# A change to a kernel

A Trainium2 kernel in Tile. Each change is traced through the code before it is run; then its result is given, and at the end why.

## The inputs

From the reference program:

~~~python
D_MODEL = 1024
BATCH = 1
SEQ = 128
DEPTH = 2
DEC_BATCH = 1
DEC_SEQ = 512
PAST_LEN = 128
GRID_W = 64
N_MIXERS = 2
N_ATTN_LAYERS = (DEPTH + 1) // 2
N_REC_LAYERS = DEPTH // 2
N_HEADS = 16
N_KV_HEADS = 4
HEAD_DIM = D_MODEL // N_HEADS
AXIS_DIM = HEAD_DIM // 2
ATTN_WIDTH = N_HEADS * HEAD_DIM
KV_WIDTH = N_KV_HEADS * HEAD_DIM
Q_BLOCK = 128
ROPE_THETA = 10000.0
REC_EXPAND = 128
N_REC_HEADS = D_MODEL // REC_EXPAND
REC_DK = REC_EXPAND
REC_DV = D_MODEL // N_REC_HEADS
REC_KEY_WIDTH = N_REC_HEADS * REC_DK
REC_VAL_WIDTH = N_REC_HEADS * REC_DV
CHUNK = 16
NORM_EPS = 1e-6
LN_EPS = 1e-5
DEEPNORM_ALPHA = (2.0 * DEPTH) ** 0.25
DEEPNORM_BETA = (8.0 * DEPTH) ** -0.25
kernel_name = "hybrid_gqa_hgrn2_diffusion_step"
_drawn_inputs = setup_inputs
def setup_inputs(seed: int = 0) -> dict:
    key = jax.random.key(seed)
    ks = jax.random.split(key, 20)
    f32 = jnp.float32
    attn_in_w = 2 * ATTN_WIDTH + 2 * KV_WIDTH
    rec_in_w = 3 * REC_KEY_WIDTH + 2 * REC_VAL_WIDTH
    return {
        'x_prompt': jax.random.normal(ks[0], (BATCH, SEQ, D_MODEL), f32),
        'x_sample': jax.random.normal(ks[1], (DEC_BATCH, DEC_SEQ, D_MODEL), f32),
        'cache_k': jax.random.normal(ks[2], (DEC_BATCH, N_ATTN_LAYERS, PAST_LEN, N_KV_HEADS, HEAD_DIM), f32),
        'cache_v': jax.random.normal(ks[3], (DEC_BATCH, N_ATTN_LAYERS, PAST_LEN, N_KV_HEADS, HEAD_DIM), f32),
        'state_rec': 0.5 * jax.random.normal(ks[4], (DEC_BATCH, N_REC_LAYERS, 2, N_REC_HEADS, REC_DK, REC_DV), f32),
        'c': jax.random.normal(ks[5], (DEC_BATCH, D_MODEL), f32),
        'c_ctx': jax.random.normal(ks[6], (D_MODEL,), f32),
        'ada_w': 0.3 * D_MODEL ** -0.5 * jax.random.normal(ks[7], (DEPTH, D_MODEL, 3 * D_MODEL), f32),
        'ada_b': 0.02 * jax.random.normal(ks[8], (DEPTH, 3 * D_MODEL), f32),
        'attn_w_in': D_MODEL ** -0.5 * jax.random.normal(ks[9], (N_ATTN_LAYERS, D_MODEL, attn_in_w), f32),
        'attn_q_gain': 1.0 + 0.05 * jax.random.normal(ks[10], (N_ATTN_LAYERS, HEAD_DIM), f32),
        'attn_k_gain': 1.0 + 0.05 * jax.random.normal(ks[11], (N_ATTN_LAYERS, HEAD_DIM), f32),
        'attn_w_out': DEEPNORM_BETA * ATTN_WIDTH ** -0.5 * jax.random.normal(ks[12], (N_ATTN_LAYERS, ATTN_WIDTH, D_MODEL), f32),
        'rec_w_in': D_MODEL ** -0.5 * jax.random.normal(ks[13], (N_REC_LAYERS, D_MODEL, rec_in_w), f32),
        'rec_lower_bounds': 0.1 * jax.random.normal(ks[14], (DEPTH, 2, REC_KEY_WIDTH), f32),
        'rec_norm_gain': 1.0 + 0.05 * jax.random.normal(ks[15], (N_REC_LAYERS, REC_DV), f32),
        'rec_w_out': DEEPNORM_BETA * REC_VAL_WIDTH ** -0.5 * jax.random.normal(ks[16], (N_REC_LAYERS, REC_VAL_WIDTH, D_MODEL), f32),
        'ln_gain': 1.0 + 0.05 * jax.random.normal(ks[17], (DEPTH, D_MODEL), f32),
        'ln_bias': 0.02 * jax.random.normal(ks[18], (DEPTH, D_MODEL), f32),
    }
def setup_inputs(seed=0):
    import zlib
    import numpy as np
    out = dict(_drawn_inputs(seed))
    spreads = {}
    factors = {'cache_k': 8.0,
     'cache_v': 8.0,
     'state_rec': 8.0,
     'attn_q_gain': 8.0,
     'attn_w_out': 5.79,
     'rec_norm_gain': 28.04}
    for name, (base, spread) in spreads.items():
        noise = np.random.default_rng([zlib.crc32(name.encode()), seed]).standard_normal(out[name].shape)
        drawn = base * np.exp(spread * noise) if base else spread * noise
        out[name] = jnp.asarray(drawn.astype(out[name].dtype))
    for name, factor in factors.items():
        out[name] = (out[name] * factor).astype(out[name].dtype)
    return out
~~~

## The kernel

This version passes the check below. Parts that the changes do not touch are left out, as marked.

~~~python
import math
from collections import deque
from contextlib import ExitStack, nullcontext
import numpy as np
import concourse.bass as bass
import concourse.tile as tile
from concourse import mybir
from concourse._compat import with_exitstack
F32 = mybir.dt.float32
F32R = mybir.dt.float32r
U8 = mybir.dt.uint8
AF = mybir.ActivationFunctionType
ALU = mybir.AluOpType
AX = mybir.AxisListType
P = 128
# ... lines 16 to 51 left out
class Side:
    def __init__(self, *items):
        self.items = list(items)
    def step(self):
        while self.items:
            ready = self.items[0][2:]
            if ready and not ready[0]():
                return False
            try:
                next(self.items[0][1])
                return True
            except StopIteration:
                self.items.pop(0)
        return False
    def until(self, name):
        while any(i[0] == name for i in self.items):
            assert self.step()
    def finish(self):
        while self.step():
            pass
def weave(main, side, ratio):
    acc = 0.0
    for _ in main:
        acc += ratio() if callable(ratio) else ratio
        while acc >= 1.0:
            acc -= 1.0
            side.step()
class Lane:
    def __init__(self):
        self.t, self.due, self.gens = 0.0, 0.0, deque()
    def add(self, gen):
        self.gens.append([gen, self.t])
    def step(self):
        gen, start = self.gens[0]
        gap = next(gen, None)
        if gap is None:
            self.gens.popleft()
            self.due = self.t
        elif start is None:
            self.due = max(self.due, self.t - SLIP) + gap
        else:
            self.due = max(self.t, start + gap)
            self.gens[0][1] = None
    def advance(self, dt):
        self.t += dt
        while self.gens and self.t >= self.due:
            self.step()
    def finish(self, left=0):
        while len(self.gens) > left:
            self.step()
def drain(gen):
    for _ in gen:
        pass
@with_exitstack
def hybrid_step(ctx: ExitStack, tc: tile.TileContext, a: dict, o: dict):
    nc = tc.nc
    PSUM = bass.MemoryType.PSUM
    def pool(name, bufs, **kw):
        return tc.tile_pool(name=name, bufs=bufs, **kw)
    const = ctx.enter_context(pool("const", 1))
    tiny = ctx.enter_context(pool("tiny", 4))
# ... lines 113 to 134 stand in the diff
    nc.scalar.dma_start(small, a["small"])
    sel = small[:, 16:18]
    adab = view(small, 18, [[3 * KT, 2], [KT, 3], [1, KT]])
    sil = const.tile([P, KT, 32], F32, name="sil")
    nc.vector.memset(sil, 0.0)
    warm = const.tile([P, 1], F32, name="warm")
    nc.scalar.activation(warm, sil[:, 0, 31:32], AF.Silu)
    nc.scalar.activation(sil[:, :, 0:2], view(small, 0, [[2, KT], [1, 2]]), AF.Silu)
    ident = const.tile([P, P], F32, name="ident")
    nc.vector.tensor_scalar(adab[:, :, 1, :], adab[:, :, 1, :], 1.0, None, ALU.add)
    identr = const.tile([P, P], F32R, name="identr")
    eps = const.tile([P, 1], F32, name="eps")
    nc.vector.memset(eps, NORM_EPS)
    mhalf = const.tile([P, NKV * TT], F32, name="mhalf")
    nc.vector.memset(mhalf, -0.5)
    gcol = [const.tile([P, 2 * KT], F32, name=f"gcol{i}") for i in range(2)]
    gated = [dram.tile([1, 2 * D], F32, name=f"gated{i}") for i in range(2)]
    shsc = [const.tile([P, 2, KT, 2], F32, name=f"shsc{i}") for i in range(2)]
    def rsqrt(out, in_, scale, eps):
        n = in_.shape[-1]
        t = tiny.tile([P, NKV * TT], F32, tag="rs", name="rs_t")
        nc.vector.tensor_scalar(t[:, :n], in_, scale, eps, ALU.mult, ALU.add)
        nc.gpsimd.tensor_tensor(out, t[:, :n], mhalf[:, :n], ALU.pow)
    ahead = deque()
    order = deque()
    def load(dst, src):
        ins = nc.sync.dma_start(dst, src)
        if len(order) >= len(rest) - 8:
            tc.keep_in_program_order(ins)
    def load_parts(dst, src, n):
        w = dst.shape[-1] // n
        for i in range(n):
            load(dst[:, i * w:(i + 1) * w], src[:, i * w:(i + 1) * w])
    def pump():
        while order:
# ... lines 170 to 182 left out
            ahead.append((src, raw))
# ... lines 184 to 197 left out
    def wtile(shape, dt, tag, name):
        ring = rings[turn[tag] % len(rings)]
        turn[tag] += 1
        return ring.tile(shape, dt, tag=tag, name=name)
    class Weights:
        def __init__(self, name, c, engs=None):
            self.h, self.l = [], []
            for i in range(2):
                hi = wtile([P, 1024], F32R, tag="whi", name="whi")
                lo = wtile([P, 1024], F32R, tag="wlo", name="wlo")
                split_piece(hi, lo, (name, c, i), engs and engs[i])
                self.h.append(hi[:].rearrange("p (k n) -> p k n", k=4))
                self.l.append(lo[:].rearrange("p (k n) -> p k n", k=4))
# ... lines 211 to 214 left out
    def take(src):
        pump()
        got, raw = ahead.popleft()
        assert got == src, (got, src)
        return raw
    rowp = ctx.enter_context(pool("rowp", 2))
    def ada_part(ps, i, raw, first=0, queued=False):
        for q in range(4):
            ins = nc.tensor.matmul(ps[32 * q:32 * q + 32, :CW], sil[:, 4 * i + q, :], raw[:, q * CW:(q + 1) * CW],
                                   start=(i == first), stop=(i != first))
            if queued and q == 0:
                tc.keep_in_program_order(ins)
        pump()
    def ada_mms(ps, layer, c, i):
        ada_part(ps, i, take((f"ada_w{layer}", c, i)))
    def ada_whole(ps, c):
        raw = take(("ada_w0", c))
        for i in range(2):
            ada_part(ps, i, raw[:, i * 1024:(i + 1) * 1024], 0, True)
    def ada_row(ps):
        row = rowp.tile([P, CW], F32, tag="row", name="row")
        nc.vector.tensor_copy(row, ps[:, :CW])
        return row
    def ada_out(layer, c, row):
        part, c4 = divmod(c, 4)
        lead = layer == 0 and part < 2
        ps = bank1("adaps2")
        for j in range(2):
            ins = nc.tensor.matmul(ps[:, 2 * j:2 * j + 2], row[:, j * P:(j + 1) * P], sel, start=True, stop=True)
            if lead and j == 0:
                tc.keep_in_program_order(ins)
        src = ps[:, :4].rearrange("p (a b) -> p a b", a=2)
        first = layer * 3 * KT + (c if lead else part * KT + 2 * c4)
        bias = view(small, 18 + first, [[KT if lead else 1, 2], [0, 2]])
        if lead:
            nc.vector.tensor_tensor(shsc[0][:, :, c, :], src, bias, ALU.add)
            return None
        if part < 2:
            nc.vector.tensor_tensor(shsc[layer][:, part, 2 * c4:2 * c4 + 2, :], src, bias, ALU.add)
            return None
        nc.vector.tensor_tensor(view(gcol[layer], 2 * c4, [[1, 2], [KT, 2]]), src, bias, ALU.add)
        return (lambda: gate_row(layer)) if c4 == 3 else None
# ... lines 257 to 264 left out
    def ada_gen(chunks):
        todo, last = None, None
        for l, c in chunks:
            ps = bank1("adaps")
            both = [take((f"ada_w{l}", c, i)) for i in range(2)]
            for i in (1, 0):
                ada_part(ps, i, both[i], 1)
            yield
            if last:
                last()
            last = todo and ada_out(*todo)
            yield
            todo = (l, c, ada_row(ps))
        if last:
            last()
        if todo:
            last = ada_out(*todo)
            yield
            if last:
                last()
                yield
# ... lines 286 to 307 left out
    PIECES = [(nh, i) for nh in range(2) for i in range(4)]
    OUT1 = [(nh, i) for i in range(4) for nh in range(2)]
    ADA = [(0, 8 + i) for i in range(4)] + [(1, i) for i in range(12)]
    ADA_AT = (0,) + ADA_CUT + (len(ADA),)
    ADA_B = [ADA[ADA_AT[n]:ADA_AT[n + 1]] for n in range(4)]
    def ada_pieces(part):
        return [p for l, c in part for p in pieces(f"ada_w{l}", c)]
    FIRST = set()
    for c in (0, 6, 7, 8, 9):
        order.extend(pieces("attn_w_in", c))
    for c in range(3):
        order.extend(pieces("attn_w_in", c + 1))
        order.extend(ada_pieces(ADA_B[c]))
    order.extend(("attn_w_out",) + p for p in PIECES[:2])
    order.extend(ada_pieces(ADA_B[3]))
    order.extend(("attn_w_out",) + p for p in PIECES[2:])
    order.extend(("rec_w_in", h, i) for h in range(RH) for i in range(5))
    order.extend(("rec_w_out", nh, i) for nh, i in OUT1)
    src = ("rec_w_out",) + OUT1[0]
    order.remove(src)
    order.insert(order.index(("rec_w_in", RH - 1, 3)), src)
    rest = list(order)
    gate = [None, None]
    left = ctx.enter_context(ExitStack())
    right = ctx.enter_context(ExitStack())
    def lpool(name, bufs):
        return left.enter_context(pool(name, bufs))
    def rpool(name, bufs):
        return right.enter_context(pool(name, bufs, side="right"))
    hp = lpool("hp", 1)
    hhi = hp.tile([P, KT, NT], F32R, tag="hhi", name="hhi")
    hlo = hp.tile([P, KT, NT], F32R, tag="hlo", name="hlo")
    gsp = lpool("gsp", 1)
    h32 = gsp.tile([P, KT, NT], F32, tag="gs", name="h32")
    gate[0] = gsp.tile([P, 2, D], F32, tag="gate", name="gate0")
    qtab = rpool("qtab", 1)
    cosq = qtab.tile([P, TS, HD], F32, name="cosq")
    sinq = qtab.tile([P, TS, HD], F32, name="sinq")
    gains = qtab.tile([P, 2, HD], F32, name="gains")
    qg, kg = gains[:, 0], gains[:, 1]
    r0 = ExitStack()
    raw0 = r0.enter_context(pool("raw0", 2, side="right"))
    pq = ExitStack()
    prep = pq.enter_context(pool("prep", 1))
# ... lines 352 to 358 stand in the diff
    def bank_any(name):
        if not pop:
            return bank1(name)[:]
        n = spin[0] % 6
        spin[0] += 1
        if n < 2:
            return bank2(name)[:, 0, :]
        return pop[0].tile([P, 512], F32, tag="po", name=name)[:] if n == 2 else bank1(name)[:]
    rtab = wa.enter_context(pool("rtab", 1))
    wpa = wa.enter_context(pool("wpa", 2))
    rings[:] = [wpb, wpa]
    cosk = rtab.tile([P, TS, HD], F32, name="cosk")
    sink = rtab.tile([P, TS, HD], F32, name="sink")
    with pool("xin", 1) as xin:
        idle = xin.tile([P, P], F32, name="idle")
        nc.gpsimd.memset(idle, 0.0)
        rope = xin.tile([P, 2, TS, HD], F32, name="rope")
        ck = prep.tile([P, CW], F32, tag="ck", name="ck")
        order.clear()
        lead = []
        for ft in range(KT):
            lead.append(("ada_w0", ft))
            if ft % 2 == 0 and ft:
                lead.append(("attn_kv", 0, ft // 2))
            lead.append(("load", h32[:, ft, :], a["xT"][:, ft, :]))
            if ft == 0:
                lead.append(("attn_kv", 0, 0))
            lead += {5: [("load", rope, a["rope"]), ("load", gains, a["gains"]), ("load", ident, a["ident"])],
                     6: [("load", ck, a["cache_k"])]}.get(ft, [])
        FIRST = {src for src in lead if src[0] != "load"}
        order.extend(lead + rest)
        def tables():
            nc.vector.tensor_copy(identr, ident)
            nc.vector.tensor_scalar(qg, qg, 1.0 / math.sqrt(HD), None, ALU.mult)
            for t, r, g in ((cosq, 0, qg), (sinq, 1, qg), (cosk, 0, kg), (sink, 1, kg)):
# ... lines 394 to 401 left out
        ps_idle = bank1("idle")
# ... lines 403 to 409 left out
        def kv_tiles():
            hi = wtile([P, 1024], F32R, tag="whi", name="kvhi")
            lo = wtile([P, 1024], F32R, tag="wlo", name="kvlo")
            wkv.append((hi, lo))
# ... lines 414 to 417 left out
        def lead_in_tile():
            pin = tc.keep_in_program_order
            hi, lo = kv_tiles()
            raw = take(("attn_kv", 0, 0))
# ... lines 422 to 458 left out
        for ft in range(KT):
            if ft == 1:
                kv_mms(0, range(3))
            ps = bank1("adaps")
# ... lines 463 to 465 left out
            row = ada_row(ps)
# ... lines 467 to 472 left out
            ada_out(0, ft, row)
# ... lines 474 to 487 left out
    r0.close()
# ... lines 489 to 510 left out
    def rms_apply(ps, n, rstd, off=0):
# ... lines 512 to 568 left out
            c0 = (tt0 + i) * P
            nc.scalar.copy(X[:, :, c0:c0 + P], pt[:].rearrange("p (a b) -> p a b", a=4))
        return back
    def tok_unit(w, tt0, n, name):
        ps = bank1(name)
        for i in range(n):
            yield from tok_gen(ps[:, i * CW:(i + 1) * CW], w, tt0 + i, hhi, hlo)
        return ps
    def q_gen(c, X):
        w = Weights("attn_w_in", c, (nc.vector, nc.vector))
        yield
        yield
        pend = None
        for tt0, n in UNITS:
            ps = yield from tok_unit(w, tt0, n, "qmm")
            rstd = rms_stat(ps, n)
            yield
            if pend:
                for i in range(pend[1]):
                    pend[0](i)
                    yield
            else:
                yield
            yield
            qn = rms_apply(ps, n, rstd)
            r = rope_apply(qn, tt0, n, cosq, sinq, qg)
            yield
            pend = (q_split(r, tt0, n, c % 2, X, bank1), n)
        yield
        yield
        yield
        for i in range(pend[1]):
            pend[0](i)
            yield
    xq = [rpool("xq0", 1)]
# ... lines 604 to 611 stand in the diff
        ws = {0: first_w}
        def settle():
            while backs:
                backs.popleft()()
        rk = rtab.tile([P, NKV * TT], F32, name="rk")
        def k_stats():
            ss = rtab.tile([P, NKV * TT], F32, name="ssk")
            for tt0, m in UNITS:
                t = kr[tt0] = rtab.tile([P, m * CW], F32, tag=f"kr{tt0}", name="kr")
                for i in range(m):
                    nc.scalar.activation(t[:, i * CW:(i + 1) * CW], acc[tt0 + i][:, :CW], AF.Square)
                nc.vector.tensor_reduce(ss[:, NKV * tt0:NKV * (tt0 + m)], t[:].rearrange("p (h d) -> p h d", d=HD), AX.X, ALU.add)
            rsqrt(rk, ss, 1.0 / HD, NORM_EPS)
        def k_norm():
            for tt0, m in UNITS:
                for i in range(m):
                    tt = tt0 + i
                    nc.vector.tensor_tensor(view(kr[tt0], i * CW, [[HD, NKV], [1, HD]]),
                                            acc[tt][:, :CW].rearrange("p (h d) -> p h d", d=HD),
                                            view(rk, NKV * tt, [[1, NKV], [0, HD]]), ALU.mult)
        def k_rope(n):
            tt0, m = UNITS[n]
            rope_apply(kr[tt0], tt0, m, cosk, sink, kg, kr[tt0])
            if tt0 == TS:
                nc.gpsimd.dma_start(o["new_k"], kr[tt0])
        def k_split(n):
            tt0, m = UNITS[n]
            backs.append(split_k(kr[tt0], m, P * (tt0 + 1)))
        def v_job(tt):
            (nc.scalar.copy, nc.vector.tensor_copy)[tt % 2](vv[:, tt + 1, :], acc[tt][:, CW:])
            if tt == TS:
                nc.gpsimd.dma_start(o["new_v"], vv[:, tt + 1, :])
        rq = rtab.tile([P, NKV * TT], F32, name="rq")
        def q_stats():
            ss = rtab.tile([P, NKV * TT], F32, name="ssq")
# ... lines 647 to 649 left out
        def q_job(n):
# ... lines 651 to 653 left out
            backs.append(lambda: [back(i) for i in range(m)])
        nc.gpsimd.dma_start(vv[:, 0, :], a["cache_v"])
        ws[6] = Weights("attn_w_in", 6, LEAD_LO)
        w = ws.pop(0)
        q0, kr = [], {}
        for n, (tt0, m) in enumerate(UNITS):
# ... lines 660 to 662 left out
            q0.append(ps)
# ... lines 664 to 673 left out
        later = [lambda n=n: q_job(n) for n in range(3)] + [lambda: backs.append(split_k(ck, 1, 0))]
        later += [lambda n=n: k_split(n) for n in range(3)]
        step = 0
        for ch in range(6, 10):
            if ch < 9:
                ws[ch + 1] = Weights("attn_w_in", ch + 1, LEAD_LO)
            w = ws.pop(ch)
            for mt in range(2):
                for j, (t0, t1) in enumerate(HALVES):
# ... lines 683 to 686 left out
                    if step % 2 or not later:
                        settle()
                    if step % 2 and later:
                        later.pop(0)()
# ... lines 691 to 699 left out
    later = []
    def defer(n, fn):
        if n == 0:
            fn()
        else:
            later.append([n, fn])
    def tick():
        due = [f for f in later if f[0] <= 1]
        later[:] = [f for f in later if f[0] > 1]
        for f in later:
            f[0] -= 1
        for _, fn in due:
            fn()
# ... lines 713 to 722 left out
    def prob_tile(name):
        ring = [p for p, n in probs for _ in range(n)]
        nprob[0] += 1
        p = ring[nprob[0] % len(ring)]
        return p.tile([P, NT], F32, tag="p", name=name, bufs=dict(probs)[p])
    def prompt_unit(c):
        st = {}
        def front():
            X = Xs[c]
            psc = bank2("pscp")
# ... lines 733 to 736 left out
            p = st["p"] = prob_tile("pp")
# ... lines 738 to 750 left out
        def trans():
            pt = bank1("ptp")
            for h in range(4):
                s = (h % 2 * 2 + h // 2) * P
                nc.tensor.transpose(pt[:, s:s + P], st["p"][:, h * P:(h + 1) * P], ident)
            st["s"] = keep_pt(pt, 512, nc.scalar.copy)
        def apply():
            pot = pop[0].tile([P, 512], F32, tag="po", name="potp")
            av_mms(pot, 5, c, [st["s"][:, j * CW:(j + 1) * CW] for j in range(2)], True, True)
            av_out(pot, gs[:, 2 * c:2 * c + 2, 512:])
        return c, [front], [trans, lambda: None], apply
    live = {}
    front_of = [0]
    back_of = [0]
    def sample_unit(c, h, qh):
        j = h % 2
        ps, pts = {}, {}
        def front(i):
            sc = bank2("sc")
# ... lines 770 to 781 left out
        def trans(k0, m):
            pt = bank1("pt")
# ... lines 784 to 790 left out
        def pair():
            mine = {k: live.pop(k) for k in list(live)}
            def apply():
                pot = pop[0].tile([P, 512], F32, tag="po", name="pot")
# ... lines 795 to 801 left out
    def att_gen(side):
        units = []
        for c in range(4):
            units.append(prompt_unit(c))
            units += [sample_unit(c, 2 * pr + j, qh) for pr in range(2) for qh in range(2) for j in range(2)]
        AHEAD = 2
        def fronts(u):
            if u >= len(units):
                return []
            c, fr = units[u][:2]
            front_of[0] = c
            side.until(f"q{c}")
            return list(fr)
        def run(f):
            f()
            tick()
        for u in range(AHEAD):
            for f in fronts(u):
                run(f)
                yield
        pending = []
        def flush():
            while pending:
                run(pending.pop(0))
                yield
        for u, (c, _, back, end) in enumerate(units):
            fr = fronts(u + AHEAD)
            for n, b in enumerate(back):
                run(b)
                yield
                if n == 1:
                    yield from flush()
                if n and fr:
                    run(fr.pop(0))
                    yield
            for f in fr:
                run(f)
                yield
# ... lines 840 to 848 stand in the diff
    wa.close()
    rings[:] = [wpb]
    sm = rpool("sm", 4)
    probs.append((sm, 4))
    xq.append(rpool("xq1", 1))
    lbr = const.tile([P, 2, 2, RH], F32, name="lbr")
    tc.keep_in_program_order(nc.scalar.dma_start(lbr, a["lb"]))
    lbt = const.tile([P, 2, RH], F32, name="lbt")
    omlb = const.tile([P, 2, RH], F32, name="omlb")
    mx = const.tile([P, 2, RH], F32, name="mx")
    nc.vector.tensor_tensor(mx, lbr[:, 0], lbr[:, 1], ALU.max)
    for i in range(2):
        nc.vector.tensor_tensor(lbr[:, i], lbr[:, i], mx, ALU.subtract)
    nc.scalar.activation(lbr, lbr, AF.Exp)
    nc.vector.tensor_tensor(mx, lbr[:, 0], lbr[:, 1], ALU.add)
    nc.vector.reciprocal(mx, mx)
    for i in range(2):
        nc.vector.tensor_tensor(lbr[:, i], lbr[:, i], mx, ALU.mult)
    nc.vector.tensor_tensor(lbt, lbr[:, 0], lbr[:, 1], ALU.add)
    nc.vector.tensor_tensor(lbt, lbt, lbr[:, 0], ALU.subtract)
    nc.vector.tensor_scalar(omlb, lbt, -1.0, 1.0, ALU.mult, ALU.add)
    wo = {}
    def wo_gen(layer, pieces, wpool):
        for nh, i in pieces:
            hi = wpool.tile([P, 1024], F32R, tag=f"wohi{nh}{i}", name="wohi")
            lo = wpool.tile([P, 1024], F32R, tag=f"wolo{nh}{i}", name="wolo")
            wo[nh, i] = tuple(t[:].rearrange("p (k n) -> p k n", k=2) for t in (hi, lo))
            split_piece(hi, lo, ("attn_w_out" if layer == 0 else "rec_w_out", nh, i), nc.vector)
            yield
    def split_act(dst_hi, dst_lo, src, eng=None):
        nc.scalar.copy(dst_hi, src)
        (eng or nc.vector).tensor_tensor(dst_lo, src, dst_hi.bitcast(F32), ALU.subtract)
    def split_gs(ks):
        for k in ks:
            split_act(hhi[:, k, :], hlo[:, k, :], gs[:, k, :])
            yield
    ws = ExitStack()
    woa, wr = [], []
    def prefetch_gen():
        wb.close()
        pq.close()
        wr.append(lpool("wr", 2))
        woa.append(ws.enter_context(pool("woa", 1)))
        yield from wo_gen(0, PIECES[:2], woa[0])
    def q_next(c):
        Xs[c] = xq[c % 2].tile([P, 4, NT], F32R, tag="X", name=f"X{c}")
        yield from q_gen(c, Xs[c])
    def mixed(q, ada):
        owed = 0.0
        for _ in q:
            yield
            owed += MIX
            while owed >= 1.0:
                owed -= 1.0
                if next(ada, True) is None:
                    yield
        yield from ada
    for c in range(1, 4):
        side.items.append((f"q{c}", mixed(q_next(c), ada_gen(ADA_B[c - 1])), lambda c=c: front_of[0] >= c - 1))
    side.items.append(("w", prefetch_gen()))
    def last_gen(ada):
        splits = split_gs(range(6))
        for n, _ in enumerate(ada):
            yield
# ... lines 913 to 927 stand in the diff
    lnp = cs.enter_context(pool("lnp", 1, side="right"))
    wob = cs.enter_context(pool("wob", 1, side="right"))
    def out_mms(ps, tt, nh, ghi, glo, ks=range(KT), cols=slice(0, 512), queued=False):
        t = slice(tt * P, (tt + 1) * P)
        for k in ks:
            hi, lo = (w[:, k % 2, cols] for w in wo[nh, k // 2])
            ins = nc.tensor.matmul(ps, ghi[:, k, t], hi, start=(k == 0), stop=False)
            if queued and k == ks[0]:
                tc.keep_in_program_order(ins)
            nc.tensor.matmul(ps, ghi[:, k, t], lo, start=False, stop=False)
            nc.tensor.matmul(ps, glo[:, k, t], hi, start=False, stop=(k == KT - 1))
    class Norm:
        def __init__(self, layer, tt, ps=None, parts=2):
            self.layer, self.tt, self.w = layer, tt, D // parts
            self.two_pass = layer == 1 and tt < TS
            if layer == 0:
                ps = bank2("outp")
            self.ps = ps and [ps[:, nh, :] for nh in range(2)]
            if layer == 0:
                self.x = lnp.tile([P, D], F32, tag="x", name="x", bufs=2)
                nc.gpsimd.dma_start(self.x, xd[tt])
            else:
                self.x = resid.pop(tt)
            self.y = lnp.tile([P, D], F32, tag="y", name="y", bufs=2)
            self.st = tiny.tile([P, parts, 6], F32, tag=f"st{parts}", name="st")
        def part(self, n, ps):
            s = slice(n * self.w, (n + 1) * self.w)
            y = self.y[:, s]
            g = gate[self.layer][:, 1 if self.tt == TS else 0, s]
            nc.vector.tensor_tensor(y, ps, g, ALU.mult)
            nc.vector.scalar_tensor_tensor(y, self.x[:, s], ALPHA, y, ALU.mult, ALU.add)
            if not self.two_pass:
                nc.vector.bn_stats(self.st[:, n, :], y)
        def finish(self):
# ... lines 962 to 967 left out
            nc.vector.bn_aggr(mv, self.st[:].rearrange("p a b -> p (a b)"))
            rsqrt(rstd, mv[:, 1:2], 1.0, LN_EPS)
            for nh in range(2):
                s = slice(nh * 512, (nh + 1) * 512)
                if self.layer == 0:
                    nc.vector.tensor_scalar(y[:, s], y[:, s], mv[:, 0:1], rstd, ALU.subtract, ALU.mult)
                else:
                    nc.vector.scalar_tensor_tensor(x[:, s], y[:, s], mv[:, 0:1], lng[:, s], ALU.subtract, ALU.mult)
                    nc.vector.scalar_tensor_tensor(x[:, s], x[:, s], rstd, lnb[:, s], ALU.mult, ALU.add)
                    (nc.sync, nc.scalar)[nh].dma_start(yd[self.tt][:, s], x[:, s])
# ... lines 978 to 1000 left out
    def h1_tile(tt, y):
        s = 1 if tt == TS else 0
        pt = bank2("h1t")
# ... lines 1004 to 1006 left out
        for nh in range(2):
            h = lnp.tile([P, 512], F32, tag="h", name="h1", bufs=2)
            for f in range(4):
                ft = 4 * nh + f
                src, dst = pt[:, nh, f * P:(f + 1) * P], h[:, f * P:(f + 1) * P]
# ... lines 1012 to 1016 left out
            f = slice(4 * nh, 4 * nh + 4)
# ... lines 1018 to 1021 left out
    def proj_gen(h, H, first):
        loc, wvg = {}, []
        def tiles():
            H["A"] = g2.tile([P, 4 * NT], F32, tag="A", name="A")
# ... lines 1026 to 1038 left out
        def load_q(i, spare=None):
            w = load(i + 2, spare)
            loc[i] = [bank2("rps")] + [t.rearrange("p (k n) -> p k n", k=KT) for t in w]
        def load_vg(spare):
            for i in range(2):
                wvg.append([t.rearrange("p (k n) -> p k n", k=4) for t in load(i, spare if i else None)])
        def vg_mms(tt):
            if tt % 4 == 0:
                loc["vg", tt // 4] = bank2("vgps")
# ... lines 1048 to 1090 left out
            nc.scalar.activation(halves(s2[:]), pv, AF.Sigmoid, scale=-1.0)
            nc.scalar.activation(A[:, ko:ko + NT], s2, AF.Copy, scale=om)
            with tc.high_priority() if h == RH - 1 and d else nullcontext():
                nc.vector.tensor_tensor(A[:, qo:qo + NT], q, T[:, fo:fo + NT], ALU.mult)
            if d == 1:
                kd = loc["kd"] = g1.tile([P, NT], F32, tag="s2", name="kd")
                nc.vector.tensor_tensor(kd, A[:, KF:KF + NT], A[:, KB:KB + NT], ALU.add)
        load_vg(None if first else gsp)
        if first:
            yield 0.0
        else:
            load_q(0)
        for tt in range(TS):
            yield from vg_mms(tt)
        if first:
            load_q(0, g2)
        yield from vg_mms(TS)
        lane.finish(1)
        tiles()
        evac_vg()
        for i in range(3):
            if i:
                load_q(i)
            yield from mms(i, 0)
            yield from mms(i, 1)
            evac(i)
        H["q"], H["kd"] = loc["q"], loc["kd"]
        yield 0.0
    lane = Lane()
    H = {}
    first = proj_gen(0, H, True)
    next(first)
    norms = {}
    for tt, nh in ((0, 0), (1, 0), (0, 1), (1, 1), (2, 0), (2, 1), (3, 0), (3, 1), (4, 0), (4, 1)):
# ... lines 1125 to 1130 stand in the diff
            with tc.high_priority() if tt == TS else nullcontext():
                norms[tt].finish()
            if tt > 1:
                h1_tile(tt - 1, norms[tt - 1].y)
            elif tt == 1:
                h1_tile(0, norms[0].y)
    for n in range(8):
        if n == 4:
            h1_tile(TS, norms[TS].y)
        next(first)
    cs.close()
    ws.close()
    ghi = hp.tile([P, KT, NT], F32R, tag="hhi", name="ghi")
    glo = hp.tile([P, KT, NT], F32R, tag="hlo", name="glo")
    cs = ExitStack()
    g2 = cs.enter_context(pool("g2", 2, side="right"))
    gx = ExitStack()
    g1 = gx.enter_context(pool("g1", 1, side="right"))
    ngain = h1p.tile([P, 1], F32, name="ngain")
    nc.scalar.dma_start(ngain, a["norm_gain"])
    masks = h1p.tile([P, 5, 32], U8, name="masks")
    mst = g1.tile([P, 5, 32], F32, tag="kt", name="mst")
    nc.scalar.dma_start(mst, a["masks"])
    nc.vector.tensor_copy(masks, mst)
    held = []
    def gla_gen(h, H, last=False):
        A, T, v, g = H["A"], H["T"], H["v"], H["g"]
        S = g1.tile([P, 2, TS, P], F32, tag="S", name="S")
        nc.scalar.dma_start(S[:, 0, 0, :], a["state"][0, h])
        nc.scalar.dma_start(S[:, 1, TS - 1, :], a["state"][1, h])
        Tb = g1.tile([P, NT], F32, tag="Tb", name="Tb")
        cur, nxt = T, Tb
        def kcopy(w, tag):
            nb = NT // (2 * w)
# ... lines 1165 to 1208 left out
        for lev in (0, 2, 4):
# ... lines 1210 to 1218 left out
            pair = bank2("lv")
# ... lines 1220 to 1223 left out
            else:
                wider = pair if last else bank2("lw")
# ... lines 1226 to 1259 left out
        kp = bank2("kp")
# ... lines 1261 to 1266 left out
        sp = bank2("sp")
# ... lines 1268 to 1282 left out
        op = bank2("op")
# ... lines 1284 to 1290 left out
        on = g1.tile([P, NT], F32, tag="on", name="on")
# ... lines 1292 to 1303 left out
        pt = bank2("oT")
# ... lines 1305 to 1312 left out
        if h == RH - 2:
            held.append(low)
# ... lines 1315 to 1317 left out
    class Residual:
        def __init__(self):
            self.todo = deque((n, tt) for n in range(4) for tt in range(TT))
            self.live = []
            self.gb = None
        def load(self, n, tt):
# ... lines 1324 to 1329 left out
            t = g1.tile([P, CW], F32, tag="rx", name="rx", bufs=2)
            pin(nc.gpsimd.dma_start(t, x1d[tt][:, c]))
            self.live.append((t, x1a[tt][:, c]))
        def step(self):
            pin = tc.keep_in_program_order
            for t, dst in self.live:
                pin(nc.gpsimd.tensor_tensor(t, t, self.gb[0], ALU.mult))
                pin(nc.gpsimd.tensor_tensor(t, t, self.gb[1], ALU.add))
                pin(nc.gpsimd.dma_start(dst, t))
            self.live = []
            for _ in range(2):
                if self.todo and not (self.live and self.todo[0][1] == 0):
                    self.load(*self.todo.popleft())
    residual = Residual()
    outs = {}
    wh = lpool("wh", 1)
    whole = []
    def wo_tiles(n):
        if n == 0:
            w = gsp.tile([P, 2, 1024], F32R, tag="gate", name="w1")
            return [w[:, 0, :], w[:, 1, :]]
        if n == 1:
            return [wr.tile([P, 1024], F32R, tag=t, name=t)[:] for t in ("whi", "wlo")]
        if n == 2:
            return [wh.tile([P, 1024], F32R, name=f"wh{i}")[:] for i in range(2)]
        if n == 3:
            return [wh.tile([P, 1024], F32R, name="wh2")[:], g2.tile([P, 1024], F32R, tag="T", name="wh3")[:]]
        if n == 4:
            for pl, t, nm in ((gsp, "gs", "w2"), (h1p, "h1lo", "w3")):
                w = pl.tile([P, 5, 1024], F32R, tag=t, name=nm)
                whole.extend([w[:, i, :], w[:, i + 1, :]] for i in (0, 2))
        return whole[n - 4]
    def wo_split(n):
        hi, lo = wo_tiles(n)
        split_piece(hi, lo, ("rec_w_out",) + OUT1[n], nc.vector, n > 3)
# ... lines 1365 to 1371 stand in the diff
    for h in range(RH):
        H = {} if h else H
        for n, dt in enumerate(proj_gen(h, H, False) if h else first):
            lane.advance(dt)
            if h == RH - 1 and n in (12, 19, 20, 21):
                wo_split((12, 19, 20, 21).index(n))
        if h == RH - 1:
            out_part(0, (0, 1))
            out_part(1, (0,))
        lane.add(gla_gen(h, H, h == RH - 1))
    while residual.todo or residual.live:
        residual.step()
    while len(lane.gens) > 2:
        lane.step()
    assert len(lane.gens) == 2
    def tail_gen():
        yield
        out_part(1, (1,))
        lane.finish(1)
        out_part(0, (2,))
        yield
        out_part(0, (3,))
        out_part(1, (2, 3))
        gate[1] = g2.tile([P, 2, D], F32, tag="A", name="gate1")
        gate_load(1)
        yield
        held.pop()()
        yield
        out_part(2, (0, 1))
        yield
        wo_split(4)
        yield
        out_part(2, (2, 3))
        wo_split(5)
        yield
# ... lines 1407 to 1409 left out
        out_part(1, (4,))
        yield
        wo_split(7)
        out_part(0, (5,))
        out_part(1, (5,))
        yield
        out_part(2, (4, 5))
        out_part(0, (6,))
        out_part(1, (6,))
        yield
        out_part(2, (6,))
        yield
    resid = {}
    def load_resid(tt):
        resid[tt] = rawp.tile([P, D], F32, tag="raw", name="x1")
        tc.keep_in_program_order(nc.gpsimd.dma_start(resid[tt], x1a[tt]))
    for tt in range(3):
        load_resid(tt)
    side = Side(("t", tail_gen()))
    weave(lane.gens[-1][0], side, SIDE_T)
    side.finish()
    gx.close()
    ls = ExitStack()
    lnp = ls.enter_context(pool("lnp1", 1, side="right"))
    ln1 = g2.tile([P, 2, D], F32, tag="A", name="ln1")
    lng, lnb = ln1[:, 0, :], ln1[:, 1, :]
    for t, nm in ((lng, "ln_g"), (lnb, "ln_b")):
        nc.scalar.dma_start(t, a[nm][1:2, :].to_broadcast((P, D)))
    for tt in range(TT):
        parts = 4 if tt == TS else 2
        norm = Norm(1, tt, outs.get(tt), parts)
        if tt in outs:
            for nh in range(2):
                out_mms(norm.ps[nh], tt, nh, ghi, glo, [KT - 1])
# ... lines 1444 to 1449 stand in the diff
                ps = bank2("outp")[:, 0, :w]
                out_mms(ps, tt, nh, ghi, glo, cols=slice(c, c + w))
                norm.part(n, ps)
        norm.finish()
        if tt + 3 < TT:
            load_resid(tt + 3)
    ls.close()
# ... lines 1457 to 1463 stand in the diff
    rows = np.repeat(np.arange(n // GRID_W, dtype=np.float32), GRID_W)
    cols = np.tile(np.arange(GRID_W, dtype=np.float32), n // GRID_W)
    ax = HD // 2
    inv = (1.0 / (np.float32(ROPE_THETA) ** (np.arange(0, ax, 2, dtype=np.float32) / np.float32(ax)))).astype(np.float32)
    ar, ac = rows[:, None] * inv[None, :], cols[:, None] * inv[None, :]
    cos = np.cos(np.concatenate([ar, ar, ac, ac], axis=-1))
    sin = np.sin(np.concatenate([ar, -ar, ac, -ac], axis=-1))
    rope = np.stack([cos, sin]).astype(np.float32).reshape(2, TS, P, HD).transpose(2, 0, 1, 3)
    sel = np.zeros((P, 2), np.float32)
    for q in range(4):
        sel[32 * q + np.arange(2), np.arange(2)] = 1.0
    i, j = np.arange(P)[:, None] % 32, np.arange(32)[None, :]
    masks = [i == j] + [(i // (2 * h) == j // (2 * h)) & (i // h != j // h) for h in (2, 4, 8, 16)]
    masks = np.stack(masks, axis=1).astype(np.float32)
    return {"ident": np.eye(P, dtype=np.float32), "rope": rope, "sel": sel, "masks": masks}
def _chunks(w, c=CW):
    k, n = w.shape
    return w.reshape(k // P, P, n // c, c).transpose(2, 1, 0, 3).reshape(n // c, P, -1)
def _layout(inputs):
    g = {k: np.asarray(v) for k, v in inputs.items()}
    r = _constants()
    r["xs"], r["xp"] = g["x_sample"][0], g["x_prompt"][0]
    x = np.concatenate([r["xs"], r["xp"]])
    r["xT"] = x.reshape(NT, KT, P).transpose(2, 1, 0)
    cond = np.stack([g["c"][0], g["c_ctx"]]).reshape(2, KT, P).transpose(2, 1, 0)
    w0 = g["ada_w"][0]
    w0 = np.concatenate([w0[:, :2 * D].reshape(D, 2, KT, P).transpose(0, 2, 1, 3).reshape(D, 2 * D), w0[:, 2 * D:]], axis=1)
    r["ada_w0"], r["ada_w1"] = _chunks(w0), _chunks(g["ada_w"][1])
    adab = g["ada_b"].reshape(2, 3, KT, P).transpose(3, 0, 1, 2)
    r["small"] = np.concatenate([cond.reshape(P, -1), r.pop("sel"), adab.reshape(P, -1)], axis=1)
    r["attn_w_in"], r["attn_w_out"] = _chunks(g["attn_w_in"][0]), _chunks(g["attn_w_out"][0], 512)
    r["rec_w_out"] = _chunks(g["rec_w_out"][0], 512)
    w = _chunks(g["rec_w_in"][0], P).reshape(5, RH, P, KT, P)
    vg = np.stack([w[3], w[4]], axis=3).reshape(RH, P, 2 * D)
# ... lines 1498 to 1506 left out
    return {k: np.ascontiguousarray(v) for k, v in r.items()}
def kernel(**inputs):
    import concourse.bacc as _bacc
    from concourse.bass_utils import run_bass_kernel_spmd as _run
    nc = _bacc.Bacc("TRN2", target_bir_lowering=False, num_devices=1, dynamic_dma_scratch_size=4096)
    arrays, a, o = {}, {}, {}
    for name, v in _layout(inputs).items():
        arrays[f"in_{name}"] = v
        a[name] = nc.dram_tensor(f"in_{name}", v.shape, mybir.dt.from_np(v.dtype), kind="ExternalInput").ap()
    for name, shape in _OUTS.items():
# ... lines 1517 to 1524 left out
~~~

## The check

Each version is built for the chip and then run in the instruction-level simulator with its race detector on. The run must end, and the outputs must be finite and agree with the reference within bounds. A version can fail by a data race, a semaphore race, a deadlock, NaN or inf, wrong values, a read of memory that it has not written, or a refusal by the build. The simulator fills memory that was never written with NaN and refuses most reads of bytes that still belong to an earlier tile. Tile gives a tile its slot at its first write; tiles of one tag take their slots in the order in which the code first writes them, while other ready work may be reordered; a deadlock over slots is found when the kernel is built.

## Change 1, to the kernel above

~~~diff
--- before.py
+++ after.py
@@ -113,22 +113,19 @@
     rawp = ctx.enter_context(pool("rawp", 6))
     dram = ctx.enter_context(pool("dram", 1, space=bass.MemoryType.DRAM))
     pools = {}
-    def bank2(name):
-        return pools["b2"].tile([P, 2, 512], F32, tag="b2", name=name)
+    turns = [0]
+    held_by = {}
+    def bank2(name, only=None):
+        ring = [pools[k] for k in ("b2", "b2b") if k in pools and (only or held_by.get("tail", k)) == k]
+        turns[0] += 1
+        return ring[turns[0] % len(ring)].tile([P, 2, 512], F32, tag="b2", name=name)
     def bank1(name):
         if "b1" not in pools:
             return bank2(name)[:, 0, :]
         return pools["b1"].tile([P, 512], F32, tag="b1", name=name)
-    class Phase:
-        def __init__(self, n2, n1):
-            self.st = ExitStack()
-            if n2:
-                pools["b2"] = self.st.enter_context(pool("b2", n2, space=PSUM))
-            pools.pop("b1", None)
-            if n1:
-                pools["b1"] = self.st.enter_context(pool("b1", n1, space=PSUM))
-        def close(self):
-            self.st.close()
+    banks = ctx.enter_context(ExitStack())
+    ph = banks.enter_context(ExitStack())
+    pools["b1"] = ph.enter_context(pool("b1", 3, space=PSUM))
     blk = tc.block(name="lead", schedule_with_timeline_sim=True)
     blk.__enter__()
     small = const.tile([P, 66], F32, name="small")
@@ -352,7 +349,6 @@
     wb = ExitStack()
     wpb = wb.enter_context(pool("wpb", 2))
     wa = ExitStack()
-    ph = Phase(0, 3)
     pst = ExitStack()
     pacc = pst.enter_context(pool("pacc", 1, space=PSUM))
     spin = [0]
@@ -604,8 +600,8 @@
     Xs = {0: xq[0].tile([P, 4, NT], F32R, tag="X", name="X0")}
     def open_rest():
         pst.close()
-        pools["b2"] = ph.st.enter_context(pool("b2", 2, space=PSUM))
-        pop.append(ph.st.enter_context(pool("pop", 1, space=PSUM)))
+        pools["b2"] = banks.enter_context(pool("b2", 2, space=PSUM, side="right"))
+        pop.append(ph.enter_context(pool("pop", 1, space=PSUM)))
     pop = []
     def lead_in(att):
         backs = deque()
@@ -840,9 +836,8 @@
             back_of[0] = c
             if end:
                 pending.append(end if len(back) == 2 else end())
-        yield from flush()
-        while later:
-            tick()
+        ending.extend(pending)
+    ending = []
     side = Side()
     att = att_gen(side)
     lead_in(att)
@@ -913,15 +908,27 @@
             if n % 2:
                 next(splits, None)
         yield from splits
-    side.items.append(("a", last_gen(ada_gen(ADA_B[3])), lambda: back_of[0] == 3))
+    side.items.append(("a", last_gen(ada_gen(ADA_B[3][:-1])), lambda: back_of[0] == 3))
     weave(att, side, lambda: SIDE_B[len(side.items) < 2])
     side.finish()
+    blk.__exit__(None, None, None)
+    last_c = ADA_B[3][-1]
+    ps = bank1("adaps")
+    both = [take((f"ada_w{last_c[0]}", last_c[1], i)) for i in range(2)]
+    for i in (1, 0):
+        ada_part(ps, i, both[i], 1)
+    last_row = ada_row(ps)
+    for f in ending:
+        f()
+    while later:
+        tick()
     ph.close()
+    pools.pop("b1")
     right.close()
     wr = wr[0]
     rings[:] = [wr]
-    blk.__exit__(None, None, None)
-    ph = Phase(4, 0)
+    pools["b2b"] = banks.enter_context(pool("b2b", 2, space=PSUM))
+    turns[0] = 1
     h1p = rpool("h1p", 1)
     h1lo = h1p.tile([P, KT, NT], F32R, tag="h1lo", name="h1lo")
     cs = ExitStack()
@@ -1125,6 +1132,8 @@
         if nh == 0:
             norms[tt] = Norm(0, tt)
         out_mms(norms[tt].ps[nh], tt, nh, hhi, hlo)
+        if (tt, nh) == (1, 1):
+            ada_out(*last_c, last_row)()
         with tc.high_priority() if tt < 2 else nullcontext():
             norms[tt].part(nh, norms[tt].ps[nh])
         if nh == 1:
@@ -1365,7 +1374,8 @@
         wo[OUT1[n]] = tuple(t.rearrange("p (k n) -> p k n", k=2) for t in (hi, lo))
     def out_part(tt, ks):
         if tt not in outs:
-            outs[tt] = bank2("outp")
+            outs[tt] = bank2("outp", "b2b" if tt < 2 else "b2")
+            held_by["tail"] = "b2"
         for k in ks:
             for nh in range(2):
                 out_mms(outs[tt][:, nh, :], tt, nh, ghi, glo, [k], queued=(k, nh) == (ks[0], 0))
@@ -1444,6 +1454,7 @@
             for nh in range(2):
                 norm.part(nh, norm.ps[nh])
         else:
+            held_by.clear()
             w = D // parts
             for n in range(parts):
                 nh, c = divmod(n * w, 512)
@@ -1457,7 +1468,7 @@
     cs.close()
     right.close()
     left.close()
-    ph.close()
+    banks.close()
 _OUTS = {"yp": (128, 1024), "ys": (512, 1024), "new_k": (128, 256), "new_v": (128, 256), "new_s": (2, RH, P, P)}
 def _constants():
     n = TS * P
~~~

### Trace

1. The hunks in order.
 - `bank2` picks from `pools["b2"]` and `pools["b2b"]` by `turns`, filtered by `only` or `held_by["tail"]`; `Phase` goes. `banks` and `ph` are stacks, and the 3-bank `b1` opens at the start.
 - `Phase(0, 3)` goes. `open_rest` puts `b2` (2 bufs) on the right side of PSUM under `banks`, and `pop` under `ph`.
 - `att_gen` no longer flushes; it stores `pending` in `ending`.
 - The last ada chunk leaves `last_gen`. The block exits earlier; the chunk's matmuls, the endings and the ticks follow. `ph` closes, `b1` is popped, and `b2b` (2 bufs) opens with `turns[0] = 1`.
 - `ada_out(*last_c, last_row)()` moves to after `out_mms` of (1, 1).
 - `out_part` puts outs 0 and 1 in `b2b` and outs 2 in `b2`; `held_by.clear()` runs at the first tile without outs; `banks.close()` ends.

2. PSUM space. `b1` takes 3 of 8 banks, and `pacc` stands above it and closes in `open_rest`. Then `b2` needs 2 x 2 = 4 banks at the right end and `pop` 1, so 3 + 1 + 4 = 8. `ph.close()` frees 4 left banks and `b2b` needs 2 x 2 = 4: again 8. On the left side the order is b1, pop closed, then b2b, which nests; `b2` alone stands on the right. `banks.close()` pops b2b, then b2, then the empty `ph`; the later close through `ctx` finds nothing. A [P, 2, 512] F32 tile is 4096 bytes, two banks, and each `[:, nh, :]` stays inside one.

3. Can `bank2` meet an empty ring? Before `open_rest`, `bank_any` returns `bank1` while `pop` is empty, and `bank1` finds `b1`. Afterwards `b2` is always present. With tail set to "b2" and `only="b2b"`, `(only or ...)` gives "b2b", which matches the second pool. With tail set and no `only`, the ring is [b2]. It is never empty in the printed calls.

4. The last chunk. ADA ends with (1, 11), so `last_c = (1, 11)` and `divmod(11, 4)` is (2, 3); `ada_out` returns the lambda, and the trailing `()` calls a function, not None. Inside `ada_gen`, chunk (1, 10) returns None and both `if last` guards skip it. The load order holds `ada_pieces(ADA_B[3])` before `PIECES[2:]`; `take` of the last two pieces comes after `side.finish()` and before any later `attn_w_out` take, so `assert got == src` holds.

5. Writes of the last chunk. `for i in (1, 0)` with first=1 gives start at i=1 and stop at i=0, in four column quadrants of 32 rows. The Trainium skill, PSUM page, puts the zero region at bank x written quadrants, so each q starts its own quadrant and no group clears another. `ada_row` copies all 128 partitions, all written. `last_row` keeps its `rowp` slot until its last read at (1, 1), and no later `ada_row` asks for one. There `bank1` falls to `bank2(name)[:, 0, :]`, and columns 0 to 3 are written by two 2-column matmuls before the add reads them.

6. Is `gate[1]` fed too late? `gcol[1]` is completed at (1, 1) and `gate_row(1)` follows. `gate_load(1)` comes in `tail_gen`, far later; Tile orders the DRAM tile's accesses. The body of `gate_row` is left out. The `shsc[1]` parts come from chunks 0 to 7 of layer 1, all before the last chunk, so `h1_tile` is fed.

7. The endings. At the last unit, `flush` runs at n == 1 and empties earlier entries, so one end remains and the lost tick between two pending functions does not arise. `pair()` itself is called inside the generator, so `live` is popped then. The end belongs to c = 3 and writes gs row 7; `split_gs(range(6))` reads rows 0 to 5 only. Could `side.finish()` now precede a deferred write of rows 0 to 5? Those belong to c at most 2, and many ticks pass during the c = 3 units. The ending and ticks run before `ph.close()` and `right.close()`, so `pop`, Xs and probability tiles are still open, and layer-0 `out_mms` comes after in code.

8. Layer-0 norms. `turns` is 1, so Norm 0 gets index 2 % 2 = 0, b2; Norm 1 gets b2b; the ada tile gets b2. Norm 0's tile was fully read by its two `part` calls, and in any case b2 has a second slot. Then `h1_tile(0)` takes the next turn. Two or three short-lived tiles stand at once, and none waits on a later tile of its own pool.

9. Middle heads: can two pools of 2 deadlock where one of 4 did not? `proj_gen` holds rps0, vg0 and vg1 until `evac_vg` or `evac`; `gla_gen` takes lv, lw, kp, sp, op and oT in between. With strict turns, rps0 in b2, vg0 in b2b, one gla tile in b2 and vg1 in b2b would fill b2b. A further gla tile in b2b before `evac_vg` would then wait for it, while `tiles()` might wait for the older head's `A`. Whether that interleaving occurs depends on the gaps yielded in the left-out lines of `vg_mms` and `gla_gen`. Without interleaved gla tiles, rps0 and vg1 share one pool and vg0 leaves a slot in the other. The printed lines do not show a cycle, yet this is the thinnest place.

10. The tail. `out_part(0, (0, 1))` and `out_part(1, (0,))` take both b2b slots, and the rest goes to b2. Before outs 2, two slots remain for gla; after it, one. Under a single pool of 4 with three outs held, one also remained, so the last head's needs (`wider = pair if last`) are met equally. Earlier b2b tiles must drain before outs 1 can be written; their readers are evacuations of earlier heads, which read no out tile.

11. Last loop. tt = 0, 1, 2 use outs and release by `part`. At tt = 3, `held_by.clear()` opens both pools; `bank2("outp")` alternates, each tile being written at k = 0 with start and read once. Nothing reads an unwritten column: `[:, 0, :w]` matches the matmul width.

12. Weighing. No certain fault was found in banks, indices, take order or flags. The riskiest new access is the alternating slots under interleaved gla and proj tiles; the deciding gaps are not printed, and the free slot of the other pool together with the unchanged total of 4 supports it. The forecast is a pass, with deadlock the next candidate.

Verdict before the run: it passes the check (chance of passing: 70 in 100).

### Result

The version passed the check.

## Why change 1 passed

A near version deadlocked:

~~~text
DeadlockException: Deadlock detected!
Tile ln1_9795 (needed by I-9796, InstDMACopy from kernel.py::1437) is waiting for a slot of tag 'A' of pool 'g2' (bufs=2); all of that tag's slots are held by A_8943, gate1_9483.
Tile kp_9673 (needed by I-9674, InstMatmult from kernel.py::1263) is waiting for a slot of tag 'b2' of pool 'b2' (bufs=2); all of that tag's slots are held by outp_9371, outp_9541.
If the tiles on a line above must be live at the same time, raise bufs= for their tag or give some of them another tag.
  line 1519, in kernel: with tile.TileContext(nc) as tc:
~~~

From that version to this one:

~~~diff
--- before.py
+++ after.py
@@ -115,6 +115,7 @@
     pools = {}
     turns = [0]
-    def bank2(name):
-        ring = [pools[k] for k in ("b2", "b2b") if k in pools]
+    held_by = {}
+    def bank2(name, only=None):
+        ring = [pools[k] for k in ("b2", "b2b") if k in pools and (only or held_by.get("tail", k)) == k]
         turns[0] += 1
         return ring[turns[0] % len(ring)].tile([P, 2, 512], F32, tag="b2", name=name)
@@ -908,8 +909,14 @@
                 next(splits, None)
         yield from splits
-    side.items.append(("a", last_gen(ada_gen(ADA_B[3])), lambda: back_of[0] == 3))
+    side.items.append(("a", last_gen(ada_gen(ADA_B[3][:-1])), lambda: back_of[0] == 3))
     weave(att, side, lambda: SIDE_B[len(side.items) < 2])
     side.finish()
     blk.__exit__(None, None, None)
+    last_c = ADA_B[3][-1]
+    ps = bank1("adaps")
+    both = [take((f"ada_w{last_c[0]}", last_c[1], i)) for i in range(2)]
+    for i in (1, 0):
+        ada_part(ps, i, both[i], 1)
+    last_row = ada_row(ps)
     for f in ending:
         f()
@@ -1126,4 +1133,6 @@
             norms[tt] = Norm(0, tt)
         out_mms(norms[tt].ps[nh], tt, nh, hhi, hlo)
+        if (tt, nh) == (1, 1):
+            ada_out(*last_c, last_row)()
         with tc.high_priority() if tt < 2 else nullcontext():
             norms[tt].part(nh, norms[tt].ps[nh])
@@ -1366,5 +1375,6 @@
     def out_part(tt, ks):
         if tt not in outs:
-            outs[tt] = bank2("outp")
+            outs[tt] = bank2("outp", "b2b" if tt < 2 else "b2")
+            held_by["tail"] = "b2"
         for k in ks:
             for nh in range(2):
@@ -1445,4 +1455,5 @@
                 norm.part(nh, norm.ps[nh])
         else:
+            held_by.clear()
             w = D // parts
             for n in range(parts):
~~~

The weak place is the tail of the last head. `outs[0]`, `outs[1]` and `outs[2]` stay live until layer-1 `Norm.part` reads them, while the last `gla_gen` still needs short-lived bank pairs such as `kp`.

The near version chose pools only by `turns[0] % len(ring)`. Its message says `kp_9673` waits for `b2`, whose two slots are held by `outp_9371` and `outp_9541`. `gate1_9483` falls between those ids, and `tail_gen` makes `gate1` after outs 0 and 1 and before outs 2. So 9541 is likely outs 2 and 9371 one of the first two. Those two come from consecutive calls, so they alternated pools, and `b2b` likely kept one slot without an accumulator that `kp` could not use. The `ln1` line is likely a consequence.

Here `bank2("outp", "b2b" if tt < 2 else "b2")` puts outs 0 and 1 in `b2b`. `held_by["tail"] = "b2"` sends every later call without `only` to `b2`, where outs 2 takes one of two slots and the other recycles. `held_by.clear()` comes only after the three outs were read.

The deciding rule, from the message and the code: a tile waits for a slot of its own pool, and a free slot in another pool does not help.

On a chip. No chip run of this version is shown, and a pass in the simulator leaves that open.

The trace in hindsight. Step 10 decided it: "take both b2b slots, and the rest goes to b2", then one slot after outs 2; the counts hold. Its "evacuations of earlier heads" is too narrow, since the last head's own `rps` and `vgps` tiles also come before the outs.

Step 12 is false in resting the forecast on "the free slot of the other pool": in the tail `b2b` is filled by outs 0 and 1, and in the near version `kp` waited for `b2` alone, so a slot elsewhere gives no help. It also named alternation the main risk, but the tail has none. Step 4's "both `if last` guards skip it" is loosely worded, though its conclusion holds: after the loop only the second guard meets the (1, 10) result, the first sees the result of the chunk before, and both results are None. Step 1's "`att_gen` no longer flushes" is false as written: only the flush at its end went, and the `yield from flush()` at n == 1 stays, as step 7 uses it.

Steps 6, 7 and 9 rested on left-out lines (`gate_row`, the sample unit's end, the gaps), step 7's "many ticks" on a guess. The pass settles step 9's doubt for the build.

To carry over. When one tile pool is split into two that take turns, count for each pool the long-lived tiles it can hold and check that a slot remains in the pool that later short-lived tiles will actually use; the combined total proves nothing.
